# A change to a kernel

A Trainium2 kernel in raw Bass. Each change is traced through the code before it is run; then its result is given, and at the end why.

## The inputs

From the reference program:

~~~python
D_MODEL = 1024
BATCH = 1
SEQ = 256
DEPTH = 1
CHUNK = 64
N_LEFT_CHUNKS = 8
BAND = (N_LEFT_CHUNKS + 1) * CHUNK
ATT_HEADS = 8
HEAD_DIM = 64
ATT_WIDTH = ATT_HEADS * HEAD_DIM
MAX_REL = 128
SGU_BLOCK = 128
SGU_GROUPS = 8
SGU_WIDTH = 512
SGU_GROUP_DIM = SGU_WIDTH // SGU_GROUPS
IN_WIDTH = 3 * ATT_WIDTH + 2 * SGU_WIDTH
N_BRANCHES = 2
N_EXPERTS = 32
TOP_K = 4
D_EXPERT = D_MODEL
SWIGLU_LIMIT = 7.0
SWIGLU_ALPHA = 1.702
EXPERT_BLOCK = 256
N_MOD = 6
EPS = 1e-6
kernel_name = "hybrid_chunk_attn_gmlp_moe_block"
_drawn_inputs = setup_inputs
def setup_inputs(seed: int = 0) -> dict:
    key = jax.random.key(seed)
    ks = jax.random.split(key, 26)
    L, D = DEPTH, D_MODEL
    def nrm(k, shape, scale):
        return jax.random.normal(k, shape, jnp.float32) * scale
    return {
        "x": nrm(ks[0], (BATCH, SEQ, D), 1.0),
        "c": nrm(ks[1], (BATCH, D), 1.0),
        "w_ada": nrm(ks[2], (L, D, N_MOD * D), D ** -0.5),
        "b_ada": nrm(ks[3], (L, N_MOD * D), 0.02),
        "g_pre_mix": 1.0 + nrm(ks[4], (L, D), 0.05),
        "g_post_mix": 1.0 + nrm(ks[5], (L, D), 0.05),
        "w_in": nrm(ks[6], (L, D, IN_WIDTH), D ** -0.5),
        "rel_bias": nrm(ks[7], (L, ATT_HEADS, 2 * MAX_REL + 1), 0.5),
        "sgu_ln_g": 1.0 + nrm(ks[8], (L, SGU_WIDTH), 0.05),
        "sgu_ln_b": nrm(ks[9], (L, SGU_WIDTH), 0.02),
        "w_spatial": nrm(ks[10], (L, SGU_GROUPS, SGU_BLOCK, SGU_BLOCK), 0.5 * SGU_BLOCK ** -0.5),
        "b_spatial": 1.0 + nrm(ks[11], (L, SGU_GROUPS, SGU_BLOCK), 0.1),
        "w_branch_a": nrm(ks[12], (L, ATT_WIDTH, D), ATT_WIDTH ** -0.5),
        "w_branch_b": nrm(ks[13], (L, SGU_WIDTH, D), SGU_WIDTH ** -0.5),
        "w_gate": nrm(ks[14], (L, D, N_BRANCHES * D), D ** -0.5),
        "b_gate": nrm(ks[15], (L, N_BRANCHES * D), 0.02),
        "w_out": nrm(ks[16], (L, D, D), D ** -0.5),
        "g_pre_ffn": 1.0 + nrm(ks[17], (L, D), 0.05),
        "g_post_ffn": 1.0 + nrm(ks[18], (L, D), 0.05),
        "w_router": nrm(ks[19], (L, D, N_EXPERTS), D ** -0.5),
        "b_router": nrm(ks[20], (L, N_EXPERTS), 0.01),
        "w_gate_up": nrm(ks[21], (L, N_EXPERTS, D, 2 * D_EXPERT), D ** -0.5),
        "b_gate_up": nrm(ks[22], (L, N_EXPERTS, 2 * D_EXPERT), 0.02),
        "w_down": nrm(ks[23], (L, N_EXPERTS, D_EXPERT, D), D_EXPERT ** -0.5),
        "b_down": nrm(ks[24], (L, N_EXPERTS, D), 0.02),
    }
def setup_inputs(seed=0):
    import zlib
    import numpy as np
    out = dict(_drawn_inputs(seed))
    spreads = {}
    factors = {'b_gate': 4.127, 'b_gate_up': 6.096, 'b_down': 8.0, 'sgu_ln_g': 3.2, 'sgu_ln_b': 3.494}
    for name, (base, spread) in spreads.items():
        noise = np.random.default_rng([zlib.crc32(name.encode()), seed]).standard_normal(out[name].shape)
        drawn = base * np.exp(spread * noise) if base else spread * noise
        out[name] = __import__('jax').numpy.asarray(drawn.astype(out[name].dtype))
    for name, factor in factors.items():
        out[name] = (out[name] * factor).astype(out[name].dtype)
    return out
~~~

## The kernel

This version passes the check below. Parts that the changes do not touch are left out, as marked.

~~~python
from contextlib import ExitStack
import concourse.bass as bass
from concourse import mybir
ALU = mybir.AluOpType
ACT = mybir.ActivationFunctionType
F32 = mybir.dt.float32
I32 = mybir.dt.int32
BF16 = mybir.dt.bfloat16
AX = mybir.AxisListType
P = 128
TOK, D = 256, 1024
TT = TOK // P
KD = D // P
AW = 512
KA = AW // P
HEADS, HD = 8, 64
NREL = 257
GROUPS = 8
NMOD = 6
NEXP, TOPK = 32, 4
F = 1024
TB = 64
NARROW = 32
NBLK = TOK // TB
BR = 256
NBR = F // BR
LIMIT, ALPHA, EPS = 7.0, 1.702, 1e-6
NEG = -1e30
BW = 3 * P
PAGE = 4096
RING = 5
PAGES = [("dve", "ada", 0, 0), ("dve", "ada", 0, 1), ("dve", "ada", 1, 0), ("dve", "ada", 1, 1)]
# ... lines 33 to 36 left out
IN_COL = {"q": 0, "k": AW, "v": 2 * AW, "u": 3 * AW, "vv": 4 * AW}
def page_of(name, part=0, half=0):
    return [n for n, pg in enumerate(PAGES) if pg[1:] == (name, part, half)][0]
def consumed(n):
    who, name, i, _ = PAGES[n]
    if who == "dve":
        return "dve_page", sum(1 for pg in PAGES[:n + 1] if pg[0] == "dve")
    if name in ("ba", "bb"):
        return "branch", KD
    if name == "wo":
        return "wo", TT
    return "proj", 4 + 2 * sum(1 for pg in PAGES[:n + 1] if pg[0] == "pe") + (0 if name == "q" else 2)
def block_program(nc, x, c, w_ada, b_ada, g_pre_mix, g_post_mix, w_in, rel_rev, sgu_ln_g, sgu_ln_b,
                  w_spatial, b_spatial, w_branch_a, w_branch_b, w_gate, b_gate, w_out, g_pre_ffn,
                  g_post_ffn, w_router, b_router, w_gate_up, b_gate_up, w_down, b_down, out):
    with ExitStack() as ctx:
        def sb(name, shape, dt=F32):
            return ctx.enter_context(nc.sbuf_tensor(name, shape, dt))
        def psum(name, shape):
            return ctx.enter_context(nc.psum_tensor(name, shape, F32))
        def sem(name):
            return ctx.enter_context(nc.semaphore(name))
        arena = sb("arena", [P, 11 * PAGE])
        def page(n, cols=PAGE):
            return arena[:, n * PAGE:n * PAGE + cols]
        def part(start, cols):
            return arena[:, start:start + cols]
# ... lines 64 to 95 left out
        gain2 = sb("gain2", [P, D])
        ident = sb("ident", [P, P])
        ones = sb("ones", [P, P])
        iota = sb("iota", [P, TOK])
        rank = sb("rank", [P, TT, NEXP])
        gate_tab = sb("gate_tab", [P, TT, NEXP])
        nblk_i = sb("nblk_i", [P, NEXP], I32)
        wide_i = sb("wide_i", [P, NEXP], I32)
        bgu = sb("bgu", [32 + NBR, 2, BR])
        pick = sb("pick", [32 + NBR, NBR, TB])
        work = sb("work", [P, 3200])
        prob = work[:, 0:2 * BW].rearrange("p (b k) -> p b k", b=2)
        probT = work[:, 768:768 + BW]
        ln_g = work[:, 1152:1152 + AW]
        ln_b = work[:, 1664:1664 + AW]
        wr = work[:, 2176:2176 + KD * NEXP].rearrange("p (k e) -> p k e", k=KD)
        before = work[:, 2432:2432 + P]
        brow = work[0:HEADS, 0:BW]
        sel = work[:, 0:128].rearrange("p (t j) -> p t j", t=TT)
        selg = work[:, 128:384].rearrange("p (t c j) -> p t c j", t=TT, c=2)
        hgT = work[:, 384:896]
        actT = work[:, 384:896]
        selgT = work[:, 896:1152].rearrange("p (t n) -> p t n", t=TT)
        y_sb = work[:, 1152:1664]
        hg = work[:, 1664:2176]
        glu = work[:, 1664:2176].rearrange("p (h n) -> p h n", h=2)
        lin = work[:, 2176:2688].rearrange("p (h n) -> p h n", h=2)
        sig = work[:, 2688:3200].rearrange("p (h n) -> p h n", h=2)
        bd_rows = work[0:NEXP, 1152:1152 + D]
        gateT = work[0:NEXP, 2560:2560 + TOK].rearrange("p (t n) -> p t n", t=TT)
        chosen = work[:, 0:64].rearrange("p (t e) -> p t e", t=TT)
        expo = work[:, 64:128].rearrange("p (t e) -> p t e", t=TT)
        over = work[:, 128:384].rearrange("p (e m) -> p e m", m=8)
        nblk_f = work[:, 384:448].rearrange("p (w e) -> p w e", w=2)
        upto = work[:, 448:512].rearrange("p (t e) -> p t e", t=TT)
        small = sb("small", [P, 352])
        c_act = small[:, 0:8]
        c_sig = small[:, 8:16]
        cb_col = small[:, 16:40]
        c_col = small[:, 16:24]
        bg_col = small[:, 24:40]
        ssq = small[:, 40:52]
# ... lines 138 to 152 left out
        UP, TOKS, TURN = (0, 1), 2, 3
        pp = psum("pp", [P, 4, 512])
        po = psum("po", [P, 4, 512])
        bias_rows = nc.dram_tensor("bias_rows", [HEADS, P, BW], F32)
        x1_dram = nc.dram_tensor("x1_dram", [P, TT, D], F32)
# ... lines 158 to 167 left out
        s_wsm = sem("s_wsm")
        s_ssx, s_scale, s_h = sem("s_ssx"), sem("s_scale"), sem("s_h")
        s_proj, s_projev = sem("s_proj"), sem("s_projev")
        s_mv, s_lnsq, s_lnn, s_lng, s_lnd = sem("s_mv"), sem("s_lnsq"), sem("s_lnn"), sem("s_lng"), sem("s_lnd")
        s_sgu, s_yb = sem("s_sgu"), sem("s_yb")
        s_score, s_soft, s_exp, s_prob = sem("s_score"), sem("s_soft"), sem("s_exp"), sem("s_prob")
        s_pT, s_pTev, s_pv, s_ya = sem("s_pT"), sem("s_pTev"), sem("s_pv"), sem("s_ya")
        s_br, s_mg, s_merged = sem("s_br"), sem("s_mg"), sem("s_merged")
        s_wo, s_sqh, s_ug, s_ssy = sem("s_wo"), sem("s_sqh"), sem("s_ug"), sem("s_ssy")
        s_x1, s_ssx1, s_h2 = sem("s_x1"), sem("s_ssx1"), sem("s_h2")
        s_spill, s_h2p, s_h2T, s_lg, s_ngm, s_ex = (sem("s_spill"), sem("s_h2p"), sem("s_h2T"), sem("s_lg"),
                                                    sem("s_ngm"), sem("s_ex"))
        s_chosen, s_rank, s_tabs, s_gT, s_gTev = (sem("s_chosen"), sem("s_rank"), sem("s_tabs"), sem("s_gT"),
                                                  sem("s_gTev"))
        s_gates, s_bd, s_open = sem("s_gates"), sem("s_bd"), sem("s_open")
        s_dve = sem("s_dve")
        s_act = sem("s_act")
        s_gup = [[sem(f"s_gup{b}{i}") for i in range(4)] for b in range(2)]
        s_bgu = [sem(f"s_bgu{b}") for b in range(2)]
        s_dlo = [sem(f"s_dlo{b}") for b in range(2)]
        s_dhi = sem("s_dhi")
        s_sel, s_hg, s_hgs, s_turn, s_turned = sem("s_sel"), sem("s_hg"), sem("s_hgs"), sem("s_turn"), sem("s_turned")
        s_selT, s_selTev = sem("s_selT"), sem("s_selTev")
        s_gu, s_glu, s_lin, s_sig = sem("s_gu"), sem("s_glu"), sem("s_lin"), sem("s_sig")
        s_tmp, s_actv, s_aT, s_aTev = sem("s_tmp"), sem("s_actv"), sem("s_aT"), sem("s_aTev")
        s_y, s_ysb, s_yrow = sem("s_y"), sem("s_ysb"), sem("s_yrow")
        s_fin, s_sqf, s_uf, s_ssf = sem("s_fin"), sem("s_sqf"), sem("s_uf"), sem("s_ssf")
        s_x1b, s_yo, s_out = sem("s_x1b"), sem("s_yo"), sem("s_out")
# ... lines 196 to 206 left out
        def page_src(n):
            _, name, i, half = PAGES[n]
            if name == "ada":
                return ada_v[:, 4 * half:4 * half + 4, i * D:(i + 1) * D]
            if name == "gate":
                return gate_v[:, :, i * 512:(i + 1) * 512]
            if name == "wo":
                return wo_v[:, 4 * i:4 * i + 4, :]
            if name in ("ba", "bb"):
                return {"ba": ba_v, "bb": bb_v}[name]
            return in_v[:, :, IN_COL[name]:IN_COL[name] + AW]
        def page_k(n, k):
            cols = D if PAGES[n][1] in ("ada", "wo", "ba", "bb") else AW
            return page(n % RING)[:, k * cols:(k + 1) * cols]
        def page_landed(eng, n):
            eng.wait_ge(s_page[n % RING], 16 * (n // RING + 1))
        def page_free(eng, n):
            signal, count = consumed(n)
            eng.wait_ge({"dve_page": s_dve_page, "branch": s_br, "wo": s_wo, "proj": s_proj}[signal], count)
        block = ctx.enter_context(nc.Block())
        @block.sync
        def _(sp):
            def small_loads(n):
                if n == 0:
                    sp.dma_start(cb_rows[0:KD, :], c.rearrange("a (k p) -> (a k) p", p=P)).then_inc(s_c, 16)
                    sp.dma_start(cb_rows[KD:3 * KD, :], b_gate.rearrange("a (k p) -> (a k) p", p=P)).then_inc(s_c, 16)
                    sp.dma_start(bm, b_ada.rearrange("a (n d) -> (a n) d", d=D)).then_inc(s_bm, 16)
                if n == 2:
                    sp.dma_start(x_sb, x_v).then_inc(s_x, 16)
                if n == 3:
                    sp.dma_start(scale, g_pre_mix[0:1, :].to_broadcast([P, D])).then_inc(s_gain[0], 16)
                if n == 5:
                    sp.dma_start(ws, w_spatial[0].rearrange("g t s -> t g s")).then_inc(s_ws, 16)
                    sp.dma_start(brow[:, P - 1:BW], rel_rev[0]).then_inc(s_brow, 16)
                    sp.dma_start(gain1, g_post_mix[0:1, :].to_broadcast([P, D])).then_inc(s_gain[1], 16)
                if n == 7:
                    sp.dma_start(gain2[:], g_post_ffn[0:1, :].to_broadcast([P, D])).then_inc(s_gain[3], 16)
                    sp.dma_start(ln_g, sgu_ln_g[0:1, :].to_broadcast([P, AW])).then_inc(s_ln, 16)
                    sp.dma_start(ln_b, sgu_ln_b[0:1, :].to_broadcast([P, AW])).then_inc(s_ln, 16)
                    sp.dma_start(wr, w_router[0].rearrange("(k p) e -> p k e", p=P)).then_inc(s_wr, 16)
                    sp.dma_start(b_rt, b_router[0:1, :].to_broadcast([P, NEXP])).then_inc(s_wr, 16)
                    for r in range(2):
                        sp.dma_start(bsb[HD * r:HD * r + HD, :, :],
                                     bs_v[r:r + 1].to_broadcast([HD, KA, P])).then_inc(s_bs, 16)
            bs_v = b_spatial[0].rearrange("(m r) t -> r m t", r=2)
            def load_bgu(slot, e):
                sp.dma_start(bgu[32 * slot:32 * slot + NBR, :, :], bgu_v[e]).then_inc(s_bgu[slot], 16)
            def load_gu(slot, e, i):
                sp.dma_start(gu_w[slot][:, 2 * i:2 * i + 2, :, :].rearrange("p k s f -> p k (s f)"),
                             gu_v[e, :, 2 * i:2 * i + 2, :]).then_inc(s_gup[slot][i], 16)
            for n in range(len(PAGES)):
                small_loads(n)
                if n == page_of("gate", 3):
                    sp.wait_ge(s_sgu, KA // 2)
                    load_gu(1, 1, 1)
                if n == page_of("wo", 0):
                    sp.wait_ge(s_lnd, TT)
                    sp.dma_start(bd_rows, b_down[0]).then_inc(s_bd, 16)
                if n >= RING:
                    page_free(sp, n - RING)
                src = page_src(n)
                sp.dma_start(page(n % RING).rearrange("p (k n) -> p k n", k=src.shape[1]),
                             src).then_inc(s_page[n % RING], 16)
            def load_dlo(slot, e):
                sp.dma_start(dlo_w[slot], dn_v[e, :, 0:4, :]).then_inc(s_dlo[slot], 16)
            def load_dhi(e):
                sp.dma_start(dhi_w, dn_v[e, :, 4:8, :]).then_inc(s_dhi, 16)
            load_bgu(0, 0)
            load_bgu(1, 1)
            page_free(sp, page_of("gate", 3))
            load_gu(0, 0, 0)
            sp.wait_ge(s_pv, HEADS)
            load_gu(1, 1, 2)
            page_free(sp, page_of("ba"))
            for slot, i in ((0, 1), (0, 2), (1, 3)):
                load_gu(slot, slot, i)
            page_free(sp, page_of("wo", 1))
            load_gu(0, 0, 3)
            load_gu(1, 1, 0)
            sp.wait_ge(s_spill, 16 * TT)
            sp.wait_ge(s_h2, TT)
            load_dlo(0, 0)
            load_dhi(0)
            sp.wait_ge(s_lg, TT)
            load_dlo(1, 1)
            sp.wait_ge(s_tabs, 1)
            done = sp.alloc_register("sp_blocks")
            sp.reg_mov(done, 0)
            def count_blocks(e):
                nb = sp.value_load(nblk_i[0:1, bass.ds(e, 1)], min_val=1, max_val=NBLK)
                sp.reg_add(done, done, nb)
                return sp.snap(done, min_val=1, max_val=NEXP * NBLK)
            total = count_blocks(0)
            sp.wait_ge(s_y, total)
            load_dhi(1)
            with sp.Fori(0, NEXP // 2 - 1) as i:
                for slot in range(2):
                    e = i * 2 + (2 + slot)
                    total = sp.snap(done, min_val=1, max_val=NEXP * NBLK)
                    sp.wait_ge(s_gu, total * 2)
                    load_bgu(slot, e)
                    for q in range(4):
                        load_gu(slot, e, q)
                    sp.wait_ge(s_y, total)
                    load_dlo(slot, e)
                    total = count_blocks(i * 2 + (1 + slot))
                    sp.wait_ge(s_y, total)
                    load_dhi(e)
            sp.dma_start(x1_back, x1_dram[:, :, :]).then_inc(s_x1b, 16)
            for t in range(TT):
                sp.wait_ge(s_yo, t + 1)
                sp.dma_start(out_v[:, t, :], y_out[:, t, :]).then_inc(s_out, 16)
            sp.wait_ge(s_out, 16 * TT)
        @block.gpsimd
        def _(pool):
            g = nc.gpsimd
            g.memset(ident[:], 0.0).then_inc(s_pool, 1)
            g.memset(ones[:], 1.0).then_inc(s_pool, 1)
            g.memset(eps_col, EPS).then_inc(s_pool, 1)
            pool.wait_ge(s_pool, 3)
            g.affine_select(out=ident[:], in_=ident[:], compare_op=ALU.not_equal, fill=1.0, base=0,
                            pattern=[[-1, P]], channel_multiplier=1).then_inc(s_const, 1)
            g.affine_select(out=before, in_=ones[:], compare_op=ALU.is_gt, fill=0.0, base=0,
                            pattern=[[1, P]], channel_multiplier=-1).then_inc(s_const, 1)
            g.iota(iota[:], pattern=[[1, TOK]], base=0, channel_multiplier=0,
                   allow_small_or_imprecise_dtypes=True).then_inc(s_const, 1)
            for slot in range(2):
                pool.wait_ge(s_const, 3 + slot)
                rows = slice(32 * slot, 32 * slot + NBR)
                g.tensor_copy(pick[rows, :, :], ident[rows, rows].rearrange("r (i a) -> r i a", a=1).to_broadcast(
                    [NBR, NBR, TB])).then_inc(s_const, 1)
            pool.wait_ge(s_brow, 16)
            g.tensor_copy(brow[:, 0:P - 1], brow[:, P - 1:P].to_broadcast([HEADS, P - 1])).then_inc(s_bfill, 1)
# ... lines 340 to 352 left out
            for t in range(TT):
# ... lines 354 to 356 left out
                pool.wait_ge(s_lng, t + 1)
                g.tensor_tensor(vv[:, t, :], vv[:, t, :], ln_b, ALU.add).then_inc(s_lnd, 1)
            for m in range(KD):
                pool.wait_ge(s_mg, m + 1)
# ... lines 361 to 367 left out
        def _(act):
# ... lines 369 to 377 left out
            act.wait_ge(s_adasum, 1)
            a.copy(shift, po[:, 2:4, :].rearrange("p b n -> p (b n)")).then_inc(s_mod_a, 1)
            bank = 0
            def evac(dst, func, n_banks=1, **kw):
                nonlocal bank
                act.wait_ge(s_proj, bank + 1)
                a.activation(dst, pp[:, bank % 4, :], func, **kw).then_inc(s_projev, 1)
                bank += 1
            def heads(buf, b):
                return buf[:, 2 * b:2 * b + 2, :].rearrange("p m t -> p (m t)")
# ... lines 388 to 402 left out
            act.wait_ge(s_h, TT)
            a.copy(shift, po[:, 0:2, :].rearrange("p b n -> p (b n)")).then_inc(s_mod_a, 1)
            for t in range(TT):
                evac(vv[:, t, :], ACT.Gelu)
# ... lines 407 to 410 left out
            def softmax_exp(h):
                act.wait_ge(s_soft, h + 1)
                a.activation(prob[:, h % 2, 0:P], prob[:, h % 2, 0:P], ACT.Exp, bias=nmax[:, h % 2, 0:1],
                             accum_out=psm[:, h % 2, 0:1])
                a.activation(prob[:, h % 2, P:BW], prob[:, h % 2, P:BW], ACT.Exp, bias=nmax[:, h % 2, 1:2],
                             accum_out=psm[:, h % 2, 1:2]).then_inc(s_exp, 1)
            softmax_exp(0)
            for h in range(HEADS):
# ... lines 419 to 426 left out
                act.wait_ge(s_pT, h + 1)
                a.copy(probT, po[:, 2, 0:BW]).then_inc(s_pTev, 1)
                if h + 1 < HEADS:
                    softmax_exp(h + 1)
            a.preload_act_table(ACT.Sqrt)
            for t in range(TT):
                act.wait_ge(s_wo, t + 1)
                a.activation(squares[:, 0:512], po[:, 2 * t, :], ACT.Square,
                             accum_out=ssq[:, 2 + 2 * t:3 + 2 * t]).then_inc(s_sqh, 1)
                act.wait_ge(s_ug, 2 * t + 1)
                act.wait_ge(s_sqh, 2 * t + 1)
                a.activation(squares[:, 512:D], po[:, 2 * t + 1, :], ACT.Square,
                             accum_out=ssq[:, 3 + 2 * t:4 + 2 * t]).then_inc(s_sqh, 1)
                a.activation(part_ms[:, t:t + 1], ssq[:, 2 + 2 * t:3 + 2 * t], ACT.Identity, scale=1.0 / D,
# ... lines 441 to 449 left out
                             bias=eps_col).then_inc(s_ssx1, 1)
                if t == TT - 1:
                    a.preload_act_table(ACT.Exp)
                for q in range(2):
                    act.wait_ge(s_h2p, 2 * t + q + 1)
                    a.copy(h2T[:, 4 * q:4 * q + 4, t * P:(t + 1) * P],
                           pp[:, q, :].rearrange("p (k t) -> p k t", k=4)).then_inc(s_h2T, 1)
            act.wait_ge(s_ngm, 1)
            for t in range(TT):
                ins = a.activation(expo[:, t, :], logit[:, t, :], ACT.Exp, bias=r1[:, t:t + 1])
            ins.then_inc(s_ex, 1)
            act.wait_ge(s_gT, 1)
            a.copy(gateT.rearrange("p t n -> p (t n)"), pp[0:NEXP, TOKS, 0:TOK]).then_inc(s_gTev, 1)
            a.preload_act_table(ACT.Sigmoid)
            item = act.alloc_register("act_item")
            act.reg_mov(item, 0)
            first_half = act.alloc_register("act_first_half")
            act.reg_mov(first_half, 1)
            act.wait_ge(s_tabs, 1)
            with act.Fori(0, NEXP) as e:
                nb = act.value_load(nblk_i[0:1, bass.ds(e, 1)], min_val=1, max_val=NBLK)
                wide = act.value_load(wide_i[0:1, bass.ds(e, 1)], min_val=0, max_val=NBLK)
                def block_of(m, it, halves):
                    w = D * m // P
                    act.wait_ge(s_turn, it)
                    a.copy(hgT[:, 0:w], pp[:, TURN, 0:w]).then_inc(s_turned, 1)
                    act.wait_ge(s_selT, it + 1)
                    a.copy(selgT.rearrange("p t n -> p (t n)"), pp[:, TOKS, 0:TT * P]).then_inc(s_selTev, 1)
                    for hh in range(2):
                        act.wait_ge(s_glu, halves[hh])
                        a.activation(sig[:, hh, 0:w // 2], glu[:, hh, 0:w // 2], ACT.Sigmoid,
                                     scale=ALPHA).then_inc(s_sig, 1)
                    for hh in range(2):
                        act.wait_ge(s_aT, halves[hh])
                        a.copy(actT[:, hh * w // 2:(hh + 1) * w // 2],
                               pp[:, (TOKS, TURN)[hh], 0:w // 2]).then_inc(s_aTev, 1)
                    act.wait_ge(s_y, it)
                    if m == TB:
                        a.copy(y_sb, pp[:, UP[0], :]).then_inc(s_ysb, 1)
                        return
                    a.copy(y_sb[:, 0:w], pp[:, UP[0], 0:w])
                    a.copy(y_sb[0:m, w:2 * w], pp[m:2 * m, UP[0], 0:w])
                    a.copy(y_sb[2 * m:3 * m, w:2 * w], pp[3 * m:P, UP[0], 0:w]).then_inc(s_ysb, 1)
                with act.Fori(0, nb) as b:
                    act.reg_add(item, item, 1)
                    it = act.snap(item, min_val=1, max_val=NEXP * NBLK)
                    halves = (act.snap(first_half, min_val=1, max_val=2 * NEXP * NBLK), it * 2)
                    with act.If(b < wide):
                        block_of(TB, it, halves)
                    with act.Else():
                        block_of(NARROW, it, halves)
                    act.reg_add(first_half, first_half, 2)
            a.preload_act_table(ACT.Sqrt)
            for t in range(TT):
                act.wait_ge(s_fin, t + 1)
                a.activation(h_sb[:, t, 0:512], po[:, 2 * t, :], ACT.Square,
                             accum_out=ssq[:, 8 + 2 * t:9 + 2 * t]).then_inc(s_sqf, 1)
                act.wait_ge(s_uf, 2 * t + 1)
# ... lines 508 to 517 left out
        def _(dve):
            v = nc.vector
            chain = 0
            def link(ins):
                nonlocal chain
                chain += 1
                ins.then_inc(s_dve, 1)
                dve.wait_ge(s_dve, chain)
# ... lines 526 to 531 left out
            def modulation(n):
                if n >= 2:
                    dve.wait_ge(s_adasum, n - 1)
                for half in range(2):
                    pg = page_of("ada", n, half)
                    page_landed(dve, pg)
                    for k in range(4):
# ... lines 539 to 548 left out
                        else:
                            ins.then_inc(s_dve_page, 1)
                            dve.wait_ge(s_dve_page, 2 * n + half + 1)
            def mod_bank(n):
                return po[:, 2:4, :] if n % 2 == 0 else po[:, 0:2, :]
            def flat2(ap):
                return ap.rearrange("p b n -> p (b n)")
# ... lines 556 to 592 left out
            def scores_bias(h):
                dve.wait_ge(s_bmask, 1)
                dve.wait_ge(s_score, h + 1)
                if h >= 2:
                    dve.wait_ge(s_pT, h - 1)
                v.tensor_tensor(prob[:, h % 2, 0:P], po[:, h % 2, 0:P], bias[:, h, P:TOK], ALU.add)
                link(v.tensor_tensor(prob[:, h % 2, P:BW], po[:, h % 2, P:BW], bias[:, h, :], ALU.add))
                v.tensor_reduce(nmax[:, h % 2, 0:1], prob[:, h % 2, 0:P], AX.X, ALU.max, negate=True)
                v.tensor_reduce(nmax[:, h % 2, 1:2], prob[:, h % 2, P:BW], AX.X, ALU.max,
                                negate=True).then_inc(s_soft, 1)
            def normalise(h):
                dve.wait_ge(s_exp, h + 1)
                link(v.reciprocal(prc[:, h % 2, :], psm[:, h % 2, :]))
                v.tensor_scalar(prob[:, h % 2, 0:P], prob[:, h % 2, 0:P], prc[:, h % 2, 0:1], None, ALU.mult)
                v.tensor_scalar(prob[:, h % 2, P:BW], prob[:, h % 2, P:BW], prc[:, h % 2, 1:2], None,
                                ALU.mult).then_inc(s_prob, 1)
            def heads_out(m):
                dve.wait_ge(s_pv, 2 * m + 2)
                v.tensor_copy(yaT[:, m, :], po[:, 3, 0:TOK]).then_inc(s_ya, 1)
            scores_bias(0)
            dve.wait_ge(s_bs, 32)
            dve.wait_ge(s_projev, 16)
            for m in range(KA):
                dve.wait_ge(s_sgu, m // 2 + 1)
                src = po[:, 2 + m // 2, (m % 2) * TOK:(m % 2 + 1) * TOK].rearrange("p (b t) -> p b t", b=TT)
                dst = prob[:, 1, 0:TOK]
                link(v.tensor_tensor(dst.rearrange("p (b t) -> p b t", b=TT), src,
                                     bsb[:, m:m + 1, :].to_broadcast([P, TT, P]), ALU.add))
                v.tensor_tensor(ybT[:, m, :], ybT[:, m, :], dst, ALU.mult).then_inc(s_yb, 1)
                dve.wait_ge(s_yb, m + 1)
            for h in range(HEADS):
                if h >= 2 and h % 2 == 0:
                    heads_out(h // 2 - 1)
                if h + 1 < HEADS:
                    scores_bias(h + 1)
                normalise(h)
            heads_out(KA - 1)
            v.memset(selgT, 0.0).then_inc(s_ysb, 1)
            for m in range(KD):
                dve.wait_ge(s_br, m + 1)
                v.tensor_tensor(gates[:, m, :], pp[:, m % 4, 0:TOK], gates[:, m, :], ALU.mult)
                v.tensor_tensor(gates[:, KD + m, :], pp[:, m % 4, TOK:2 * TOK], gates[:, KD + m, :],
                                ALU.mult).then_inc(s_mg, 1)
            dve.wait_ge(s_mod_a, 2)
            for t in range(TT):
                dve.wait_ge(s_wo, t + 1)
                v.tensor_tensor(h_sb[:, t, 512:D], po[:, 2 * t + 1, :], gain1[:, 512:D], ALU.mult).then_inc(s_ug, 1)
                dve.wait_ge(s_sqh, 2 * t + 1)
                v.tensor_tensor(h_sb[:, t, 0:512], po[:, 2 * t, :], gain1[:, 0:512], ALU.mult).then_inc(s_ug, 1)
                dve.wait_ge(s_ug, 2 * t + 2)
                dve.wait_ge(s_ssy, t + 1)
# ... lines 644 to 664 left out
            for t in range(TT):
                link(v.tensor_tensor_scan(upto[:, t, :], ones[:, 0:NEXP], equal[:, t, :], 0.0, ALU.mult, ALU.add))
                link(v.scalar_tensor_tensor(out=equal[:, t, :], in0=upto[:, t, :], scalar=r1[:, 2 + t:3 + t],
                                            in1=equal[:, t, :], op0=ALU.is_le, op1=ALU.mult))
            v.tensor_tensor(chosen, above, equal, ALU.add).then_inc(s_chosen, 1)
            dve.wait_ge(s_chosen, 1)
            dve.wait_ge(s_ex, 1)
            link(v.tensor_tensor(expo, expo, chosen, ALU.mult))
            link(v.tensor_reduce(r1[:, 4:6], expo, AX.X, ALU.add))
            link(v.reciprocal(r1[:, 6:8], r1[:, 4:6]))
            for t in range(TT):
                ins = v.tensor_scalar(gate_tab[:, t, :], expo[:, t, :], r1[:, 6 + t:7 + t], None, ALU.mult)
            ins.then_inc(s_gates, 1)
            dve.wait_ge(s_gates, 1)
            dve.wait_ge(s_rank, 1)
            counts = nblk_f[:, 1, :]
            link(v.tensor_copy(counts, pp[:, 0, 2 * NEXP:3 * NEXP]))
            for m in range(8):
                ins = v.tensor_scalar(over[:, :, m], counts, float((TB, NARROW)[m // 4] + TB * (m % 4)), None, ALU.is_gt)
            link(ins)
            for w in range(2):
                ins = v.tensor_reduce(nblk_f[:, w, :], over[:, :, 4 * w:4 * w + 4], AX.X, ALU.add)
            link(ins)
            v.tensor_scalar(nblk_i[:], nblk_f[:, 0, :], 1.0, None, ALU.add)
            v.tensor_copy(wide_i[:], nblk_f[:, 1, :])
            link(v.scalar_tensor_tensor(out=rank[:], in0=pp[:, 0, 0:2 * NEXP].rearrange("p (t e) -> p t e", t=TT),
                                        scalar=1.0, in1=chosen, op0=ALU.add, op1=ALU.mult))
            v.tensor_scalar(rank[:], rank[:], -1.0, None, ALU.add).then_inc(s_tabs, 1)
            dve.wait_ge(s_open, 1)
            v.memset(y_sb, 0.0).then_inc(s_ysb, 1)
            dve.wait_ge(s_tabs, 1)
            dve.wait_ge(s_const, 5)
            item = dve.alloc_register("dve_item")
            dve.reg_mov(item, 0)
            first_half = dve.alloc_register("dve_first_half")
            dve.reg_mov(first_half, 1)
            with dve.Fori(0, NEXP) as e:
                nb = dve.value_load(nblk_i[0:1, bass.ds(e, 1)], min_val=1, max_val=NBLK)
                wide = dve.value_load(wide_i[0:1, bass.ds(e, 1)], min_val=0, max_val=NBLK)
                def block_of(m, it, halves):
                    w = D * m // P
                    dve.wait_ge(s_hg, it)
                    v.tensor_copy(hg[:, 0:w], pp[:, TOKS, 0:w]).then_inc(s_hgs, 1)
                    for hh in range(2):
                        n = halves[hh]
# ... lines 710 to 720 left out
                with dve.Fori(0, nb) as b:
                    dve.reg_add(item, item, 1)
                    it = dve.snap(item, min_val=1, max_val=NEXP * NBLK)
                    halves = (dve.snap(first_half, min_val=1, max_val=2 * NEXP * NBLK), it * 2)
                    dve.wait_ge(s_selT, it)
                    places = iota[:, bass.ds(b * TB, TB)]
                    for t in range(TT):
                        rk = rank[:, t, bass.ds(e, 1)]
                        gt = gate_tab[:, t, bass.ds(e, 1)]
                        v.tensor_scalar(sel[:, t, :], places, rk, None, ALU.is_equal)
                        for c in range(2):
                            ins = v.tensor_scalar(selg[:, t, c, :], places, rk, gt, ALU.is_equal, ALU.mult)
                    ins.then_inc(s_sel, 1)
                    with dve.If(b < wide):
                        block_of(TB, it, halves)
                    with dve.Else():
                        block_of(NARROW, it, halves)
                    dve.reg_add(first_half, first_half, 2)
            dve.wait_ge(s_x1b, 16)
            for t in range(TT):
                dve.wait_ge(s_fin, t + 1)
                v.tensor_tensor(y_out[:, t, 512:D], po[:, 2 * t + 1, :], gain2[:, 512:D], ALU.mult).then_inc(s_uf, 1)
                dve.wait_ge(s_sqf, 2 * t + 1)
                v.tensor_tensor(y_out[:, t, 0:512], po[:, 2 * t, :], gain2[:, 0:512], ALU.mult).then_inc(s_uf, 1)
                dve.wait_ge(s_uf, 2 * t + 2)
                dve.wait_ge(s_ssf, t + 1)
# ... lines 747 to 750 left out
        def _(pe):
            t_ = nc.tensor
            pe.wait_ge(s_const, 1)
            pe.wait_ge(s_c, 32)
            t_.transpose(pp[:, 0, 0:3 * KD], cb_rows, ident[0:3 * KD, 0:3 * KD]).then_inc(s_cT, 1)
            def modulation_sum(n):
                if n == 0:
# ... lines 758 to 774 left out
            def next_bank():
                nonlocal bank
                if bank >= 4:
                    pe.wait_ge(s_projev, bank - 3)
                bank += 1
                return pp[:, (bank - 1) % 4, :]
# ... lines 781 to 789 left out
            def page_T(name):
                pg = page_of(name)
                page_landed(pe, pg)
                for b in range(2):
                    ps = next_bank()
                    for i in range(2):
                        m = 2 * b + i
                        for k in range(KD):
                            mm = t_.matmul(ps[:, i * TOK:(i + 1) * TOK], page_k(pg, k)[:, m * P:(m + 1) * P],
                                           hT[:, k, :], start=(k == 0), stop=(k == KD - 1))
                    mm.then_inc(s_proj, 1)
            def page_rows(name):
                pg = page_of(name)
                page_landed(pe, pg)
                for t in range(TT):
                    ps = next_bank()
                    for k in range(KD):
                        mm = t_.matmul(ps, hT[:, k, t * P:(t + 1) * P], page_k(pg, k), start=(k == 0),
                                       stop=(k == KD - 1))
                    mm.then_inc(s_proj, 1)
# ... lines 810 to 824 left out
            def spatial():
                pe.wait_ge(s_lnd, TT)
                pe.wait_ge(s_wsm, 1)
                pe.wait_ge(s_mod_v, 2)
# ... lines 829 to 837 left out
            def scores(h):
                m, r = h // 2, HD * (h % 2)
                if h == 0:
                    pe.wait_ge(s_projev, 10)
                    pe.wait_ge(s_mod_v, 3)
                if h >= 2:
                    pe.wait_ge(s_soft, h - 1)
                t_.matmul(po[:, h % 2, 0:P], qT[r:r + HD, m, 0:P], kT[r:r + HD, m, 0:P], start=True, stop=True)
                t_.matmul(po[:, h % 2, P:BW], qT[r:r + HD, m, P:TOK], kT[r:r + HD, m, :], start=True,
                          stop=True).then_inc(s_score, 1)
            scores(0)
            scores(1)
            def gate_group(n):
                pg = page_of("gate", n // 2)
                if n % 2 == 0:
                    page_landed(pe, pg)
                ps = next_bank()
                for i in range(2):
                    m = 2 * (n % 2) + i
                    for k in range(KD):
                        mm = t_.matmul(ps[:, i * TOK:(i + 1) * TOK], page_k(pg, k)[:, m * P:(m + 1) * P], hT[:, k, :],
                                       start=(k == 0), stop=(k == KD - 1))
                mm.then_inc(s_proj, 1)
            gate_group(0)
            spatial()
            for h in range(HEADS):
# ... lines 864 to 879 left out
                for b in range(TT):
                    mm = t_.matmul(po[r:r + HD, 3, col + P:col + TOK], v_sb[:, b, h * HD:(h + 1) * HD],
                                   probT[:, (1 + b) * P:(2 + b) * P], start=(b == 0), stop=(b == 1))
                mm.then_inc(s_pv, 1)
# ... lines 884 to 888 left out
            for m in range(KD):
                if m >= 4:
                    pe.wait_ge(s_mg, m - 3)
                for half, (pg, src) in enumerate(((pga, yaT), (pgb, ybT))):
                    for k in range(KA):
                        mm = t_.matmul(pp[:, m % 4, half * TOK:(half + 1) * TOK], page_k(pg, k)[:, m * P:(m + 1) * P],
                                       src[:, k, :], start=(k == 0), stop=(k == KA - 1))
                mm.then_inc(s_br, 1)
            for i in range(2):
                page_landed(pe, page_of("wo", i))
            for t in range(TT):
                for k in range(KD):
                    if t == 0:
                        pe.wait_ge(s_merged, k + 1)
                    for half in range(2):
                        mm = t_.matmul(po[:, 2 * t + half, :], mergedT[:, k, t * P:(t + 1) * P],
                                       page_k(page_of("wo", k // 4), k % 4)[:, half * 512:(half + 1) * 512],
                                       start=(k == 0), stop=(k == KD - 1))
                mm.then_inc(s_wo, 1)
            pe.wait_ge(s_wr, 32)
            pe.wait_ge(s_mg, KD)
            for t in range(TT):
                pe.wait_ge(s_h2, t + 1)
                for q in range(2):
                    if t:
                        pe.wait_ge(s_h2T, q + 1)
                    for i in range(4):
                        mm = t_.transpose(pp[:, q, i * P:(i + 1) * P], h_sb[:, t, (4 * q + i) * P:(4 * q + i + 1) * P],
                                          ident[:])
                    mm.then_inc(s_h2p, 1)
                for k in range(KD):
                    if k % 4 == 0:
                        pe.wait_ge(s_h2T, 2 * t + k // 4 + 1)
                    mm = t_.matmul(pp[:, 2 + t, 0:NEXP], h2T[:, k, t * P:(t + 1) * P], wr[:, k, :], start=(k == 0),
                                   stop=(k == KD - 1))
                mm.then_inc(s_lg, 1)
            pe.wait_ge(s_const, 5)
            pe.wait_ge(s_chosen, 1)
            t_.matmul(pp[:, 0, 0:NEXP], before, chosen[:, 0, :], start=True, stop=True)
            for col, second in ((NEXP, before), (2 * NEXP, ones[:])):
                t_.matmul(pp[:, 0, col:col + NEXP], ones[:], chosen[:, 0, :], start=True, stop=False)
                mm = t_.matmul(pp[:, 0, col:col + NEXP], second, chosen[:, 1, :], start=False, stop=True)
            mm.then_inc(s_rank, 1)
            pe.wait_ge(s_gates, 1)
            for t in range(TT):
                mm = t_.transpose(pp[0:NEXP, TOKS, t * P:(t + 1) * P], gate_tab[:, t, :], ident[:])
            mm.then_inc(s_gT, 1)
            pe.wait_ge(s_gTev, 1)
            pe.wait_ge(s_bd, 16)
            for t in range(TT):
                for half in range(2):
                    mm = t_.matmul(po[:, 2 * t + half, :], gateT[:, t, :], bd_rows[:, half * 512:(half + 1) * 512],
                                   start=True, stop=False, skip_group_check=True)
                mm.then_inc((s_selT, s_open)[t], 1)
            pe.wait_ge(s_open, 1)
            pe.wait_ge(s_tabs, 1)
            def combine(it, last=False):
                pe.wait_ge(s_ysb, it + 1)
                for t in range(TT):
                    for j in range(2):
                        mm = t_.matmul(po[:, 2 * t + j, :], selgT[j * TB:(j + 1) * TB, t, :],
                                       y_sb[j * TB:(j + 1) * TB, :], start=False, stop=last, skip_group_check=True)
                    if last:
                        mm.then_inc(s_fin, 1)
            def block_of(m, it, halves, slot, landed, dhi_landed):
                tiles, w = P // m, D * m // P
                q = w // P
                pe.wait_ge(s_sel, it)
                for t in range(TT):
                    for j in range(tiles):
                        mm = t_.matmul(pp[j * m:(j + 1) * m, TOKS, 0:w], sel[:, t, 0:m],
                                       h_sb[:, t, j * w:(j + 1) * w], start=(t == 0), stop=(t == TT - 1))
                mm.then_inc(s_hg, 1)
                combine(it)
                pe.wait_ge(s_hgs, it)
                for i in range(q):
                    mm = t_.transpose(pp[:, TURN, i * P:(i + 1) * P], hg[:, i * P:(i + 1) * P], ident[:])
                mm.then_inc(s_turn, 1)
                pe.wait_ge(s_bgu[slot], landed)
                for t in range(TT):
                    mm = t_.transpose(pp[:, TOKS, t * P:(t + 1) * P], selg[:, t, :, :].rearrange("p c j -> p (c j)"),
                                      ident[:])
                mm.then_inc(s_selT, 1)
                rows = slice(32 * slot, 32 * slot + NBR)
                for hh in range(2):
                    for j in range(tiles):
                        r, off = divmod(j * w + hh * w // 2, BR)
                        t_.matmul(pp[j * m:(j + 1) * m, UP[hh], 0:w].rearrange("p (s f) -> p s f", s=2),
                                  pick[rows, r, 0:m], bgu[rows, :, off:off + w // 2], start=True, stop=False,
                                  skip_group_check=True)
                pe.wait_ge(s_turned, it)
                for hh in range(2):
                    for k in range(KD):
# ... lines 982 to 984 left out
                        for j in range(tiles):
                            col = j * w + hh * w // 2
                            mm = t_.matmul(pp[j * m:(j + 1) * m, UP[hh], 0:w].rearrange("p (s f) -> p s f", s=2),
                                           hgT[:, at:at + m], gu_w[slot][:, k, :, col:col + w // 2], start=False,
                                           stop=(k == KD - 1), skip_group_check=True)
                    mm.then_inc(s_gu, 1)
                def turn_half(hh):
                    pe.wait_ge(s_actv, halves[hh])
                    for i in range(q // 2):
                        mm = t_.transpose(pp[:, (TOKS, TURN)[hh], i * P:(i + 1) * P], sig[:, hh, i * P:(i + 1) * P],
                                          ident[:])
                    mm.then_inc(s_aT, 1)
# ... lines 997 to 1001 left out
                for n, k in enumerate(order):
# ... lines 1003 to 1010 left out
                    for j in range(tiles):
                        mm = t_.matmul(pp[j * m:(j + 1) * m, UP[0], 0:w], actT[:, at:at + m],
                                       wd[:, j * w:(j + 1) * w], start=(n == 0), stop=(n == KD - 1))
                mm.then_inc(s_y, 1)
            item = pe.alloc_register("pe_item")
            pe.reg_mov(item, 0)
# ... lines 1017 to 1034 left out
_INS = ["x", "c", "w_ada", "b_ada", "g_pre_mix", "g_post_mix", "w_in", "rel_bias", "sgu_ln_g", "sgu_ln_b",
        "w_spatial", "b_spatial", "w_branch_a", "w_branch_b", "w_gate", "b_gate", "w_out", "g_pre_ffn",
        "g_post_ffn", "w_router", "b_router", "w_gate_up", "b_gate_up", "w_down", "b_down"]
_OUTS = [((1, TOK, D), "float32")]
def kernel(**inputs):
# ... lines 1040 to 1045 left out
    for name in _INS:
# ... lines 1047 to 1051 left out
        args.append(nc.dram_tensor(f"in_{name}_dram", a.shape, _mybir.dt.from_np(a.dtype), kind="ExternalInput").ap())
    for i, (shape, dtype) in enumerate(_OUTS):
        dt = _mybir.dt.from_np(_np.dtype(dtype))
        args.append(nc.dram_tensor(f"out_{i}_dram", shape, dt, kind="ExternalOutput").ap())
# ... lines 1056 to 1059 left out
~~~

## The check

Each version is built for the chip and then run in the instruction-level simulator with its race detector on. The run must end, and the outputs must be finite and agree with the reference within bounds. A version can fail by a data race, a semaphore race, a deadlock, NaN or inf, wrong values, a read of memory that it has not written, or a refusal by the build. The simulator fills memory that was never written with NaN and refuses most reads of bytes that still belong to an earlier tile.

## Change 1, to the kernel above

~~~diff
--- before.py
+++ after.py
@@ -121,8 +121,6 @@
         glu = work[:, 1664:2176].rearrange("p (h n) -> p h n", h=2)
         lin = work[:, 2176:2688].rearrange("p (h n) -> p h n", h=2)
         sig = work[:, 2688:3200].rearrange("p (h n) -> p h n", h=2)
-        bd_rows = work[0:NEXP, 1152:1152 + D]
-        gateT = work[0:NEXP, 2560:2560 + TOK].rearrange("p (t n) -> p t n", t=TT)
         chosen = work[:, 0:64].rearrange("p (t e) -> p t e", t=TT)
         expo = work[:, 64:128].rearrange("p (t e) -> p t e", t=TT)
         over = work[:, 128:384].rearrange("p (e m) -> p e m", m=8)
@@ -177,9 +175,8 @@
         s_x1, s_ssx1, s_h2 = sem("s_x1"), sem("s_ssx1"), sem("s_h2")
         s_spill, s_h2p, s_h2T, s_lg, s_ngm, s_ex = (sem("s_spill"), sem("s_h2p"), sem("s_h2T"), sem("s_lg"),
                                                     sem("s_ngm"), sem("s_ex"))
-        s_chosen, s_rank, s_tabs, s_gT, s_gTev = (sem("s_chosen"), sem("s_rank"), sem("s_tabs"), sem("s_gT"),
-                                                  sem("s_gTev"))
-        s_gates, s_bd, s_open = sem("s_gates"), sem("s_bd"), sem("s_open")
+        s_chosen, s_rank, s_tabs, s_gT = sem("s_chosen"), sem("s_rank"), sem("s_tabs"), sem("s_gT")
+        s_gates, s_bd, s_zero = sem("s_gates"), sem("s_bd"), sem("s_zero")
         s_dve = sem("s_dve")
         s_act = sem("s_act")
         s_gup = [[sem(f"s_gup{b}{i}") for i in range(4)] for b in range(2)]
@@ -231,9 +228,8 @@
                     sp.dma_start(cb_rows[0:KD, :], c.rearrange("a (k p) -> (a k) p", p=P)).then_inc(s_c, 16)
                     sp.dma_start(cb_rows[KD:3 * KD, :], b_gate.rearrange("a (k p) -> (a k) p", p=P)).then_inc(s_c, 16)
                     sp.dma_start(bm, b_ada.rearrange("a (n d) -> (a n) d", d=D)).then_inc(s_bm, 16)
-                if n == 2:
+                if n == 4:
                     sp.dma_start(x_sb, x_v).then_inc(s_x, 16)
-                if n == 3:
                     sp.dma_start(scale, g_pre_mix[0:1, :].to_broadcast([P, D])).then_inc(s_gain[0], 16)
                 if n == 5:
                     sp.dma_start(ws, w_spatial[0].rearrange("g t s -> t g s")).then_inc(s_ws, 16)
@@ -260,8 +256,10 @@
                     sp.wait_ge(s_sgu, KA // 2)
                     load_gu(1, 1, 1)
                 if n == page_of("wo", 0):
-                    sp.wait_ge(s_lnd, TT)
-                    sp.dma_start(bd_rows, b_down[0]).then_inc(s_bd, 16)
+                    sp.wait_ge(s_zero, 2)
+                    for j in range(2):
+                        sp.dma_start(y_sb[j * TB:j * TB + NEXP, :],
+                                     b_down[0][:, j * 512:(j + 1) * 512]).then_inc(s_bd, 16)
                 if n >= RING:
                     page_free(sp, n - RING)
                 src = page_src(n)
@@ -297,21 +295,21 @@
                 sp.reg_add(done, done, nb)
                 return sp.snap(done, min_val=1, max_val=NEXP * NBLK)
             total = count_blocks(0)
-            sp.wait_ge(s_y, total)
-            load_dhi(1)
             with sp.Fori(0, NEXP // 2 - 1) as i:
                 for slot in range(2):
                     e = i * 2 + (2 + slot)
                     total = sp.snap(done, min_val=1, max_val=NEXP * NBLK)
                     sp.wait_ge(s_gu, total * 2)
                     load_bgu(slot, e)
-                    for q in range(4):
+                    load_gu(slot, e, 0)
+                    sp.wait_ge(s_y, total)
+                    load_dhi(e - 1)
+                    for q in range(1, 4):
                         load_gu(slot, e, q)
-                    sp.wait_ge(s_y, total)
                     load_dlo(slot, e)
-                    total = count_blocks(i * 2 + (1 + slot))
-                    sp.wait_ge(s_y, total)
-                    load_dhi(e)
+                    count_blocks(i * 2 + (1 + slot))
+            sp.wait_ge(s_y, sp.snap(done, min_val=1, max_val=NEXP * NBLK))
+            load_dhi(NEXP - 1)
             sp.dma_start(x1_back, x1_dram[:, :, :]).then_inc(s_x1b, 16)
             for t in range(TT):
                 sp.wait_ge(s_yo, t + 1)
@@ -459,7 +457,9 @@
                 ins = a.activation(expo[:, t, :], logit[:, t, :], ACT.Exp, bias=r1[:, t:t + 1])
             ins.then_inc(s_ex, 1)
             act.wait_ge(s_gT, 1)
-            a.copy(gateT.rearrange("p t n -> p (t n)"), pp[0:NEXP, TOKS, 0:TOK]).then_inc(s_gTev, 1)
+            for j in range(2):
+                a.copy(selgT[j * TB:j * TB + NEXP, :, :].rearrange("p t n -> p (t n)"),
+                       pp[0:NEXP, TOKS, 0:TOK]).then_inc(s_ysb, 1)
             a.preload_act_table(ACT.Sigmoid)
             item = act.alloc_register("act_item")
             act.reg_mov(item, 0)
@@ -627,7 +627,8 @@
                     scores_bias(h + 1)
                 normalise(h)
             heads_out(KA - 1)
-            v.memset(selgT, 0.0).then_inc(s_ysb, 1)
+            v.memset(y_sb, 0.0).then_inc(s_zero, 1)
+            v.memset(selgT, 0.0).then_inc(s_zero, 1)
             for m in range(KD):
                 dve.wait_ge(s_br, m + 1)
                 v.tensor_tensor(gates[:, m, :], pp[:, m % 4, 0:TOK], gates[:, m, :], ALU.mult)
@@ -690,8 +691,6 @@
             link(v.scalar_tensor_tensor(out=rank[:], in0=pp[:, 0, 0:2 * NEXP].rearrange("p (t e) -> p t e", t=TT),
                                         scalar=1.0, in1=chosen, op0=ALU.add, op1=ALU.mult))
             v.tensor_scalar(rank[:], rank[:], -1.0, None, ALU.add).then_inc(s_tabs, 1)
-            dve.wait_ge(s_open, 1)
-            v.memset(y_sb, 0.0).then_inc(s_ysb, 1)
             dve.wait_ge(s_tabs, 1)
             dve.wait_ge(s_const, 5)
             item = dve.alloc_register("dve_item")
@@ -922,6 +921,10 @@
                     mm = t_.matmul(pp[:, 2 + t, 0:NEXP], h2T[:, k, t * P:(t + 1) * P], wr[:, k, :], start=(k == 0),
                                    stop=(k == KD - 1))
                 mm.then_inc(s_lg, 1)
+            zeros = selgT.rearrange("p t n -> p (t n)").bitcast(BF16)
+            for b in range(4):
+                mm = t_.matmul(po[:, b, :], zeros[:, 0:P], zeros, start=True, stop=False, skip_group_check=True)
+            mm.then_inc(s_selT, 1)
             pe.wait_ge(s_const, 5)
             pe.wait_ge(s_chosen, 1)
             t_.matmul(pp[:, 0, 0:NEXP], before, chosen[:, 0, :], start=True, stop=True)
@@ -933,14 +936,7 @@
             for t in range(TT):
                 mm = t_.transpose(pp[0:NEXP, TOKS, t * P:(t + 1) * P], gate_tab[:, t, :], ident[:])
             mm.then_inc(s_gT, 1)
-            pe.wait_ge(s_gTev, 1)
-            pe.wait_ge(s_bd, 16)
-            for t in range(TT):
-                for half in range(2):
-                    mm = t_.matmul(po[:, 2 * t + half, :], gateT[:, t, :], bd_rows[:, half * 512:(half + 1) * 512],
-                                   start=True, stop=False, skip_group_check=True)
-                mm.then_inc((s_selT, s_open)[t], 1)
-            pe.wait_ge(s_open, 1)
+            pe.wait_ge(s_bd, 32)
             pe.wait_ge(s_tabs, 1)
             def combine(it, last=False):
                 pe.wait_ge(s_ysb, it + 1)
~~~

### Trace

1. The diff, hunk by hunk.
- Views: `bd_rows` (work 1152:2176, 32 rows) and `gateT` (work 2560:2816) go.
- Semaphores: `s_gTev` and `s_open` go, `s_zero` comes.
- `small_loads`: `x_sb` and `scale` loads move from n == 2 and 3 to n == 4.
- Before page `wo` 0: wait on `s_zero` 2, then two DMAs of `b_down` halves into `y_sb` rows 0:32 and 64:96, `s_bd` to 32.
- SP expert loop: `load_dhi` is moved between the `load_gu` calls.
- ACT: one copy into `gateT` becomes two copies into `selgT`, each `s_ysb` +1.
- DVE: `y_sb` and `selgT` are zeroed after `heads_out(KA - 1)`; the late `y_sb` memset and the `s_open` wait go.
- PE: four bf16 zero matmuls open the `po` banks and give `s_selT` +1; the bias matmuls and the `s_gTev` and `s_open` waits go.

2. Loads of `x_sb` and `scale`. Could a later issue deadlock? At n == 4 `if n >= RING` is false, so no wait stands before either load. Their semaphores `s_x` and `s_gain[0]` keep their counts. Nothing printed uses these buffers without those semaphores; the order is harmless on the printed lines.

3. Does the early memset of `y_sb` destroy live data? `y_sb` is work 1152:1664, which is `ln_g`. PE `spatial()` begins with `pe.wait_ge(s_lnd, TT)`, and DVE waits on `s_sgu` in the SGU loop before this memset. `s_lnd` follows `s_lng`, so the `ln_g` products are done. `selgT` is 896:1152, the end of `probT`; the last reader is PV for head 7, and `heads_out(3)` waits `s_pv` 8. Both memsets are ordered by those waits.

4. Does the `s_zero` wait on SP hang? It needs attention finished, hence the q, k, v, u, vv and gate pages. The list in lines 33 to 36 is left out; the SP code after the loop frees `gate` 3, then `ba`, then `wo` 1, consistent with `wo` after them. `s_zero` has two DVE increments and one waiter asking 2. No cycle shows in the printed lines.

5. The bias DMAs. Source `b_down[0][:, j*512:(j+1)*512]` is [32, 512]; destination `y_sb[0:32]`, then `y_sb[64:96]`, each [32, 512]. Full completion is 16 + 16 = 32, the value of `pe.wait_ge(s_bd, 32)`. Rows 32:64 and 96:128 remain zero. These shapes and counts agree.

6. Zero matmuls. `selgT` flattened is 256 fp32 columns, 512 in bf16; `zeros[:, 0:P]` is [128, 128], the moving operand [128, 512], and the output one full bank of 512 fp32. Are the zeros there? PE has passed `pe.wait_ge(s_mg, KD)`, and `s_mg` is incremented by DVE operations behind both memsets; the PSUM page of the Trainium skill gives the VectorE queue as strict FIFO. `start=True` over 128 partitions clears and sets the bits of all four quadrants, so later `start=False` matmuls add onto zero.

7. Are the old `po` contents still read? PE waited `s_h2` 2. DVE multiplies both halves of `po` before `s_ssy` is passed, and ACT's squares feed `ssq` and so `s_ssy`. `s_h2` follows `s_x1`, which needs these. All `po` readers precede the zero matmuls.

8. `s_selT` early. It reaches 1 before the rank matmuls. DVE at it = 1 passes `dve.wait_ge(s_selT, it)` and writes `sel`, work 0:128, over `chosen` 0:64, which the rank matmuls read. DVE has already done `dve.wait_ge(s_rank, 1)`, raised by the last rank matmul. That overlap is ordered. ACT's `s_selT` wait of it + 1 = 2 is met only by block 1's selector transposes, as before.

9. `s_ysb` and `combine(1)`. It waits 2, met by the two ACT copies, and no DVE increment remains. `selgT[j*64:j*64+32, t, :]` holds gates transposed; the product with `y_sb` half j goes to `po[:, 2t + j, :]`, the right half of the bias. Block 1's ACT copies then take `s_ysb` to 3, awaited by `combine(2)`. At the last block, N, `combine` waits N + 1 of N + 1 available before its own copy. The values are right. ACT writes to `selgT` follow PE's zero matmul reads through `s_gT`.

10. SP loop. First trip, e = 2: total = nb0; waits `s_gu` 2·nb0, loads `gu` part 0, waits `s_y` nb0, then `load_dhi(1)`; later counts expert 1. Second, e = 3: total nb0 + nb1, `load_dhi(2)`. Middle, i = 7, slot 0, e = 16: `load_dhi(15)` after expert 14. Last, e = 31: `load_dhi(30)`, then `count_blocks(30)`; after the loop `s_y` through expert 30, `load_dhi(31)`. Each high half lands once, in order, after its predecessor is consumed.

11. The waits that went with the removed block. PE writes the gate transposes to `pp[0:NEXP, TOKS, ...]`, bank 2, and ACT reads them: `pp[0:NEXP, TOKS, 0:TOK]`, now twice. Earlier `pe.wait_ge(s_gTev, 1)` held PE until that read ended. Now PE passes `s_bd` 32 (SP's DMAs) and `s_tabs` 1 (DVE), then enters `block_of` for it = 1: `pe.wait_ge(s_sel, it)`, then matmuls into `pp[j * m:(j + 1) * m, TOKS, 0:w]` with w = 512 or 256. These cover partitions 0:32, columns 0:256 of bank 2. Does any of the three waits imply ACT's copies?

12. `s_tabs` comes from DVE after `s_gates` and `s_rank`; DVE's last ACT wait before it is `dve.wait_ge(s_ex, 1)`, ahead of the copies. `s_sel` comes after `dve.wait_ge(s_selT, 1)`, met by the zero matmuls, which precede the copies; formerly `s_open` also carried the order through DVE. `s_bd` needs only `s_zero`. The one wait that covers the copies, `pe.wait_ge(s_ysb, it + 1)`, sits in `combine(it)`, called after the `hg` matmuls. So a PE write and an ACT read of the same bank and quadrant are unordered. The PSUM page of the Trainium skill makes such an overlap a bank collision and asks for a semaphore by bank × quadrant.

13. Lines 1017 to 1034, which call `block_of`, are left out, and `block_of` is partly left out; the diff changes none of them, and the sequence from `s_sel` to the `TOKS` matmuls is printed whole. In time, DVE's table chain may outlast two short copies, so values could come out right by chance, but nothing printed enforces that.

14. Weighing. The arithmetic, counts, dhi schedule and zeroing hold. The bf16 view is a small build risk. The first fault met is the unordered pair on `pp` bank `TOKS`: ACT's second gate copy against block 1's gather matmul. The forecast is that the race detector reports a data race there.

Verdict before the run: it fails with a data race (chance of passing: 20 in 100).

### Result

The version failed with a data race.

~~~text
PsumBankConflict: PSUM bank conflict (core 0): PE WRITE(pp) and the earlier Activation READ(pp) both use PSUM bank 2, partitions 0-31, and nothing orders them: the earlier instruction is Activation instruction #83 and engine PE is only synchronized with Activation instructions through #81.
Prior Instruction I-504 : ACT TensorCopy out=[dt.float32@work_set+205696:[[3200, 32], [1, 256]]] in=[dt.float32@pp_set+1024:[[2048, 32], [1, 256]]]  update:S[s_ysb]++1
Current Instruction I-1939 :  PE Matmult wait:S[s_sel]>=R[PE_PE_pe_item_snap_1833] out=[dt.float32@pp_set+1024:[[2048, 32], [1, 256]]] in=[dt.float32@h_sb_set:[[2048, 128], [1, 256]], dt.float32@work_set:[[3200, 128], [1, 32]]] start_tensor_calc=True stop_tensor_calc=False tile_size=(128, 32) tile_position=(0, 0) 
~~~

## Trying a fix

Steps 11 and 12 found it. Activation #83 (I-504, offsets 205696 and 1024) is the j = 1 copy; PE I-1939 is the bank-2 gather, synchronized only through #81. PE needs both copies' `s_ysb` increments before `block_of`, where `s_gTev` stood; waiting there spares every later block.

~~~diff
--- before.py
+++ after.py
@@ -937,4 +937,5 @@
                 mm = t_.transpose(pp[0:NEXP, TOKS, t * P:(t + 1) * P], gate_tab[:, t, :], ident[:])
             mm.then_inc(s_gT, 1)
+            pe.wait_ge(s_ysb, 2)
             pe.wait_ge(s_bd, 32)
             pe.wait_ge(s_tabs, 1)
~~~

Both gate copies raise `s_ysb` after reading bank 2, so a count of 2 puts the gather behind them. They need only `s_gT`, already raised by PE, so no cycle arises. The third increment follows block 1's `s_y`, hence this wait, and `combine(1)` still asks 2. The remaining risk is a second race or wrong value, hidden by this stop, in the expert loop or the moved loads; the printed order shows none. Chance of passing: 90 in 100.

The patched version passed the check.

The run confirms that PE now orders its first `TOKS` gather behind both gate copies, and that no second fault shows in the simulator; the patched version was not run on a chip. The patch cures the fault and keeps every line of the change. It rules out any overlap of block 1's gather with the copies, which is the order that was missing, and leaves the wait in `combine(1)` redundant.

## Why change 1 failed

The PSUM page of the Trainium skill decides this: two engines on one bank × quadrant must be ordered by a semaphore. Before the change, `pe.wait_ge(s_gTev, 1)` held PE until ACT had read the gate transposes out of bank `TOKS`.

On a chip the page gives an error and wrong data if the two accesses overlap; whether they would in time is not run.

The trace in hindsight. The forecast before the run was right. Steps 11 and 12 decided it, by listing the waits left to PE once `s_gTev` was gone; step 14 named the second copy, as the message does. Step 12, "`s_bd` needs only `s_zero`": SP has also passed `page_free` and `s_sgu` waits earlier on its queue; none of them covers the copies. Step 12, "The one wait that covers the copies": `pe.wait_ge(s_turned, it)` covers them too, also too late. Step 7 rests on the left-out lines that raise `s_ssy` and `s_h2`, steps 3 and 4 partly on left-out PV and page-list lines. The patched version keeps the bf16 `zeros` matmuls and passed, which settles for the build and the simulator step 14's doubt.

To carry over. When a change deletes an evacuation semaphore because a later wait covers the same copies, find the next access by another engine to that PSUM bank and quadrant and check that some wait, direct or through a third engine, orders it behind the copies, and not only the reader of the copied data.
